# A change to a kernel

A Trainium2 kernel in Tile for eight cores. Each change is traced through the code before it is run; then its result is given, and at the end why.

## The inputs

From the reference program:

~~~python
D_MODEL = 1024
BATCH = 1
SEQ = 1024
DEPTH = 1
CHUNK = 64
CONV_WIDTH = 512
CONV_GROUPS = 8
CONV_TAPS = 3
N_HEADS = 8
HEAD_DIM = 64
ATTN_WIDTH = N_HEADS * HEAD_DIM
D_FF = 4 * D_MODEL
Q_BLOCK = 128
N_MOD = 6
EPS = 1e-6
IN_COLS = 3 * CONV_WIDTH + 3 * ATTN_WIDTH + 2 * D_MODEL
kernel_name = "hybrid_shortconv_stickbreaking_block"
_drawn_inputs = setup_float32
def setup_float32(seed: int = 0) -> dict:
    key = jax.random.key(0)
    ks = jax.random.split(key, 16)
    f32 = jnp.float32
    L, D = DEPTH, D_MODEL
    def nrm(k, shape, fan_in):
        return jax.random.normal(k, shape, f32) * (fan_in ** -0.5)
    def gain(k):
        return 1.0 + 0.05 * jax.random.normal(k, (L, D), f32)
    return {
        "x": jax.random.normal(ks[0], (BATCH, SEQ, D), f32),
        "c": jax.random.normal(ks[1], (BATCH, D), f32),
        "w_ada": nrm(ks[2], (L, D, N_MOD * D), D) * 0.5,
        "b_ada": 0.01 * jax.random.normal(ks[3], (L, N_MOD * D), f32),
        "g_pre_mix": gain(ks[4]),
        "g_post_mix": gain(ks[5]),
        "g_pre_mlp": gain(ks[6]),
        "g_post_mlp": gain(ks[7]),
        "w_in": nrm(ks[8], (L, D, IN_COLS), D),
        "conv_w": nrm(ks[9], (L, CONV_TAPS, CONV_WIDTH), CONV_TAPS),
        "w_proj_conv": nrm(ks[10], (L, CONV_WIDTH, D), CONV_WIDTH),
        "w_proj_attn": nrm(ks[11], (L, ATTN_WIDTH, D), ATTN_WIDTH),
        "w_out": nrm(ks[12], (L, D, D), D),
        "w_mlp_in": nrm(ks[13], (L, D, D_FF), D),
        "w_mlp_out": nrm(ks[14], (L, D_FF, D), D_FF),
    }
def setup_float32(seed=0):
    import zlib
    import numpy as np
    out = dict(_drawn_inputs(seed))
    spreads = {}
    factors = {'b_ada': 3.55, 'g_post_mlp': 2.777}
    for name, (base, spread) in spreads.items():
        noise = np.random.default_rng([zlib.crc32(name.encode()), seed]).standard_normal(out[name].shape)
        drawn = base * np.exp(spread * noise) if base else spread * noise
        out[name] = __import__('jax').numpy.asarray(drawn.astype(out[name].dtype))
    for name, factor in factors.items():
        out[name] = (out[name] * factor).astype(out[name].dtype)
    return out
def setup_inputs():
    return {k: jnp.asarray(v).astype(jnp.bfloat16) for k, v in setup_float32(0).items()}
~~~

## The kernel

This version passes the check below. Parts that the changes do not touch are left out, as marked.

~~~python
from contextlib import ExitStack
from concourse import mybir, bass
import concourse.tile as tile
from concourse.libnrt import PhysicalAddress, get_dma_mask_from_physical, logical_to_physical_core_id
ACT = mybir.ActivationFunctionType
ALU = mybir.AluOpType
AX = mybir.AxisListType
BF = mybir.dt.bfloat16
F32 = mybir.dt.float32
ET = mybir.EngineType
G8 = [list(range(8))]
SH = ("core_a", "core_b", "hbm")
EPS = 1e-6
NEG = 30000.0
def input_shard_spec():
    return {
        "x": (None, SH, None),
        "w_ada": (None, SH, None),
        "c": (None, SH),
        "conv_w": (None, None, SH),
        "w_mlp_in": (None, None, "hbm"),
        "w_mlp_out": (None, "hbm", None),
    }
def kernel(tc, ins, outs):
    nc = tc.nc
    x_in = ins["x"][0]
    out = outs[0][0]
    pid = nc.partition_id()
    es = ExitStack()
    with es:
        sb = es.enter_context(tc.sbuf_pool(name="sb", bufs=1))
        ps = es.enter_context(tc.psum_pool(name="ps", bufs=1))
        es1 = ExitStack()
        s1 = es1.enter_context(tc.sbuf_pool(name="s1", bufs=1))
        es.enter_context(tc.manual_schedule(engines={ET.PE, ET.Activation, ET.DVE, ET.Pool, ET.SP}))
        def mm_tile(name):
            return ps.tile([128, 512], F32, name=name, tag="mm", bufs=2)
        def zz_tile(name):
            return ps.tile([128, 512], F32, name=name, tag="zz", bufs=4)
        def tp_tile(name):
            return ps.tile([128, 8, 128], BF, name=name, tag="tp", bufs=1)
        def acc_tile(name):
            return ps.tile([128, 512], F32, name=name, tag="acc", bufs=1)
        def small(name, n=1, dt=F32):
            return sb.tile([128, n], dt, name=name)
        def slot(m):
            return 2 * (m % 4) + m // 4
        xr = s1.tile([128, 1024], BF, name="xr")
        nc.sync.dma_start(out=xr[:], in_=x_in)
        wada = s1.tile([128, 6144], BF, name="wada")
        wa_in = ins["w_ada"][0]
        cT = small("cT", 1, BF)
        nc.sync.dma_start(out=cT[:], in_=ins["c"][:, :].rearrange("b p -> p b"))
        nc.sync.dma_start(out=wada[:, 0:2048], in_=wa_in[:, 0:2048])
        epst = small("epst")
        nc.gpsimd.memset(epst[:], EPS)
        dsq = small("dsq")
        nc.scalar.activation(dsq[:], epst[:], ACT.Sqrt)
        ones = small("ones", 128, BF)
        nc.gpsimd.memset(ones[:], 1.0)
        cst = sb.tile([128, 512], BF, name="cst")
        ident = cst[:, 0:128]
        ntri = cst[:, 128:256]
        nones = cst[:, 256:384]
        maskb = cst[:, 384:512]
        nc.gpsimd.affine_select(ident, ones[:], [[-1, 128]], ALU.is_equal, 0.0, base=0, channel_multiplier=1)
        nc.gpsimd.memset(nones, -1.0)
        nc.gpsimd.affine_select(ntri, nones, [[-1, 128]], ALU.is_ge, 0.0, base=0, channel_multiplier=1)
        nc.gpsimd.memset(maskb, -NEG)
        nc.gpsimd.affine_select(maskb, maskb, [[-1, 128]], ALU.is_ge, 0.0, base=0, channel_multiplier=1)
        prm = s1.tile([128, 128], BF, name="prm")
        nc.vector.memset(prm[:], 0.0)
        prm2 = s1.tile([128, 128], BF, name="prm2")
        nc.vector.memset(prm2[:], 0.0)
        w_in = ins["w_in"][0]
        wraw = s1.tile([128, 8, 640], BF, name="wraw")
        gates = []
        def wcol(s):
            d = nc.sync.dma_start(out=wraw[:, :, 64 * s:64 * s + 64], in_=w_in[:, bass.ds(pid * 64 + 512 * s, 64)].rearrange("(k p) n -> p k n", p=128))
            while gates:
                after(d, gates.pop(), "gate")
        wcol(3)
        wcol(2)
        nc.sync.dma_start(out=prm[0:48, :], in_=ins["b_ada"][0].rearrange("(j p) -> j p", p=128))
        nc.sync.dma_start(out=prm[48:56, :], in_=ins["g_pre_mix"][0].rearrange("(j p) -> j p", p=128))
        wcol(4)
        nc.sync.dma_start(out=prm2[0:8, :], in_=ins["g_pre_mlp"][0].rearrange("(j p) -> j p", p=128))
        wcol(5)
        chain = []
        depth = [4]
        def hold():
            gates.append(nc.gpsimd.nop())
        def after(d, inst, why):
            tc.add_manual_dep(d.ins, inst.ins.name, mybir.DependencyInfo(mybir.DependencyClass.Sync, mybir.DependencyReason.DATA), reason=why)
        def bulk(dst, src):
            d = nc.sync.dma_start(out=dst, in_=src)
            while gates:
                after(d, gates.pop(), "gate")
            if len(chain) >= depth[0]:
                after(d, chain[-depth[0]], "throttle")
            chain.append(d)
        zcol = small("zcol", 128, BF)
        nc.vector.memset(zcol[:], 0.0)
        onesm = small("onesm", 128, BF)
        nc.gpsimd.memset(onesm[:], 1.0 / 128.0)
        eps2 = small("eps2")
        nc.gpsimd.memset(eps2[:], EPS * EPS)
        mgA = sb.tile([128, 9, 16], F32, name="mgA")
        mgB = sb.tile([128, 8, 32], F32, name="mgB")
        HK = [(0, 1), (1, 1), (2, 2), (4, 2), (6, 2)]
        hTq = [s1.tile([128, 8, n, 128], BF, name="hT%d" % k0) for k0, n in HK]
        def hk(k):
            i = max(i for i, (k0, n) in enumerate(HK) if k0 <= k)
            return hTq[i], k - HK[i][0]
        tG = [sb.tile([128, 8, 2, 64], BF, name="tG%d" % w) for w in range(2)]
        Ec = sb.tile([64, 8, 128], BF, name="Ec")
        Ea = sb.tile([64, 8, 128], BF, name="Ea")
        junk = s1.tile([128, 1024], BF, name="junk")
        ssh = small("ssh", 2)
        sse = small("sse")
        rsx = small("rsx")
        nc.scalar.activation(junk[:, 0:512], xr[:, 0:512], ACT.Square, scale=1.0 / 32.0, accum_out=ssh[:, 0:1])
        nc.vector.scalar_tensor_tensor(junk[:, 512:1024], xr[:, 512:1024], 1.0 / 1024.0, xr[:, 512:1024], ALU.mult, ALU.mult, accum_out=ssh[:, 1:2])
        nc.vector.tensor_scalar(sse[:], ssh[:, 1:2], EPS, None, ALU.add)
        nc.scalar.activation(rsx[:], ssh[:, 0:1], ACT.Sqrt, bias=sse[:])
        nc.vector.reciprocal(rsx[:], rsx[:])
        dg = small("dg", 128, BF)
        nc.vector.tensor_scalar(dg[:], ident, rsx[:], None, ALU.mult)
        def keep_warm(n, w=512):
            warm = acc_tile("warm")
            for _ in range(n):
                if w <= 128:
                    nc.tensor.matmul(warm[:, 0:w], lhsT=zcol[:], rhs=zcol[:, 0:w], start=True, stop=True)
                else:
                    nc.tensor.matmul(warm[:, 0:w], lhsT=ident, rhs=cst[:, 0:w], start=True, stop=True)
        keep_warm(22, 128)
        mpA = mm_tile("mpA")
        xrp = ps.tile([128, 8, 128], BF, name="xrp", tag="zz", bufs=4)
        xrT = sb.tile([128, 8, 128], BF, name="xrT")
        for k in range(8):
            nc.tensor.transpose(xrp[:, slot(k), :], xr[:, k * 128:(k + 1) * 128], ident)
        keep_warm(5, 128)
        xp = [zz_tile("xp") for _ in range(2)]
        xT = s1.tile([128, 8, 128], BF, name="xT")
        for j in range(16):
            nc.tensor.matmul(mpA[:, j:j + 1], lhsT=wada[:, j * 128:(j + 1) * 128], rhs=cT[:], start=True, stop=True)
        for k in range(8):
            nc.tensor.matmul(xp[k // 4][:, (k % 4) * 128:(k % 4 + 1) * 128], lhsT=xr[:, k * 128:(k + 1) * 128], rhs=dg[:], start=True, stop=True)
        msA = small("msA", 16)
        nc.vector.tensor_copy(msA[:], mpA[:, 0:16])
        def xevac(k0, n, eng):
            dst = xT[:, k0:k0 + n, :].rearrange("p k t -> p (k t)")
            src = xp[k0 // 4][:, (k0 % 4) * 128:(k0 % 4 + n) * 128]
            eng(dst, src)
        xevac(0, 1, nc.vector.tensor_copy)
        xevac(1, 1, nc.scalar.copy)
        xevac(2, 2, nc.vector.tensor_copy)
        xevac(4, 4, nc.scalar.copy)
        nc.scalar.copy(xrT[:], xrp[:])
        prmT_ps = mm_tile("prmT_ps")
        nc.tensor.matmul(prmT_ps[:, 0:128], lhsT=prm[:], rhs=ident, start=True, stop=True)
        prmT = small("prmT", 128)
        nc.vector.tensor_copy(prmT[:], prmT_ps[:, 0:128])
        nc.vector.tensor_copy(mgA[:, 8, 0:8], prmT_ps[:, 0:8])
        nc.vector.tensor_scalar(mgA[:, 8, 8:16], prmT_ps[:, 8:16], 1.0, None, ALU.add)
        cs = ExitStack()
        cc = cs.enter_context(tc.collective(replica_groups=G8, shared_outs=[mgA[:, 0:8, :]] + [t[:] for t in hTq] + [mgB[:], tG[0][:], tG[1][:], Ec[:], Ea[:]], sems=10))
        sA, sB, sAt, sGA, sGB = cc.sems[:5]
        sC = sB
        sX = cc.sems[5:10]
        iA = cc.remote_dma_broadcast_einops(mgA[:, 0:8, :], msA[:], remote_sem=sA, repeat="R p f -> S p R f")
        iX = [cc.remote_dma_broadcast_einops(hTq[i][:].rearrange("p r k t -> p r (k t)"), xT[:, k0:k0 + n, :].rearrange("p k t -> p (k t)"), remote_sem=sX[i], repeat="R p f -> S p R f") for i, (k0, n) in enumerate(HK)]
        hold()
        cc.wait_inc(sA, iA, acquire=[mgA[:, 0:8, :]])
        keep_warm(8)
        def mod_sum(mg, lo, n, nm):
            md = small("md" + nm, n)
            nc.vector.tensor_reduce(md[:], mg[:].rearrange("p r j -> p j r"), axis=AX.X, op=ALU.add)
            nc.vector.tensor_tensor(md[:], md[:], prmT[:, lo:lo + n], ALU.add)
            return md
        md1 = small("md1", 16)
        nc.vector.tensor_reduce(md1[:], mgA[:].rearrange("p r j -> p j r"), axis=AX.X, op=ALU.add)
        gs1 = small("gs1", 8)
        nc.vector.tensor_tensor(gs1[:], md1[:, 8:16], prmT[:, 48:56], ALU.mult)
        sh1 = small("sh1", 8, BF)
        for i in range(len(HK)):
            cc.wait_inc(sX[i], iX[i], acquire=[hTq[i][:]])
        wt = s1.tile([128, 8, 640], BF, name="wt")
        def wscale(k, lo, hi, act=False, pool=False):
            if act:
                nc.scalar.activation(wt[:, k, lo:hi], wraw[:, k, lo:hi], ACT.Copy, scale=gs1[:, k:k + 1])
            elif pool:
                nc.gpsimd.tensor_scalar(wt[:, k, lo:hi], wraw[:, k, lo:hi], gs1[:, k:k + 1], None, ALU.mult)
            else:
                nc.vector.tensor_scalar(wt[:, k, lo:hi], wraw[:, k, lo:hi], gs1[:, k:k + 1], None, ALU.mult)
        wscale(0, 128, 256)
        wscale(1, 128, 256)
        wscale(0, 256, 384, act=True)
        wscale(1, 256, 384, act=True)
        for k in range(2, 8):
            wscale(k, 128, 384, act=(k % 4 == 2))
        nc.vector.tensor_copy(sh1[:], md1[:, 0:8])
        dsp = small("dsp")
        nc.scalar.activation(dsp[:], epst[:], ACT.Softplus)
        wcol(0)
        wcol(1)
        nc.sync.dma_start(out=prm2[8:16, :], in_=ins["g_post_mix"][0].rearrange("(j p) -> j p", p=128))
        nc.sync.dma_start(out=prm2[16:24, :], in_=ins["g_post_mlp"][0].rearrange("(j p) -> j p", p=128))
        for i in range(2):
            nc.sync.dma_start(out=prm2[32:35, 64 * i:64 * i + 64], in_=ins["conv_w"][0])
        nc.sync.dma_start(out=wraw[:, :, 384:640], in_=w_in[:, bass.ds(pid * 256 + 3072, 256)].rearrange("(k p) n -> p k n", p=128))
        for q in range(4):
            bulk(wada[:, 2048 + 1024 * q:3072 + 1024 * q], wa_in[:, 2048 + 1024 * q:3072 + 1024 * q])
        wpc = sb.tile([128, 4, 1024], BF, name="wpc")
        wpa = sb.tile([128, 4, 1024], BF, name="wpa")
        wo = sb.tile([128, 8, 1024], BF, name="wo")
        for dst, nm in ((wpc, "w_proj_conv"), (wpa, "w_proj_attn")):
            for h in range(4):
                bulk(dst[:, h:h + 1, :], ins[nm][0][128 * h:128 * (h + 1), :].rearrange("(s p) n -> p s n", p=128))
        for h, n in [(0, 1), (1, 1), (2, 1), (3, 1), (4, 1), (5, 1), (6, 2)]:
            bulk(wo[:, h:h + n, :], ins["w_out"][0][128 * h:128 * (h + n), :].rearrange("(k p) n -> p k n", p=128))
        w1 = ins["w_mlp_in"][0]
        w2 = ins["w_mlp_out"][0]
        NG = 4
        wis, wos = [], []
        def load_group(g, pool, bufs):
            a = pool.tile([128, 8, 512], BF, name="wi", tag="w8", bufs=bufs)
            b = pool.tile([128, 4, 1024], BF, name="wmo", tag="w8", bufs=bufs)
            wis.append(a)
            wos.append(b)
            for h in range(4):
                bulk(a[:, 2 * h:2 * h + 2, :], w1[256 * h:256 * (h + 1), g * 512:(g + 1) * 512].rearrange("(k p) n -> p k n", p=128))
                yield
            for h in range(4):
                bulk(b[:, h:h + 1, :], w2[g * 512 + 128 * h:g * 512 + 128 * (h + 1), :].rearrange("(k p) n -> p k n", p=128))
                yield
        loads = [load_group(0, sb, 4), load_group(1, sb, 4)]
        def load(n):
            for _ in range(n):
                while loads and next(loads[0], "end") == "end":
                    loads.pop(0)
        load(6)
        bias = small("bias", 5)
        bq = small("bq")
        bg = small("bg", 2)
        def biasmm(gs):
            pb = acc_tile("pb")
            for g in gs:
                for k in range(8):
                    nc.tensor.matmul(pb[:, g:g + 1], lhsT=wraw[:, k, g * 128:(g + 1) * 128], rhs=sh1[:, k:k + 1], start=(k == 0), stop=(k == 7))
            for lo, hi in ((0, 1), (1, 3), (3, 5)):
                if lo in gs:
                    nc.vector.tensor_copy(bias[:, lo:hi], pb[:, lo:hi])
        def hx(k, c):
            t, i = hk(k)
            return t[:, 4 * c:4 * c + 4, i, :]
        def proj(p, g, c, ks):
            for k in ks:
                nc.tensor.matmul(p[:], lhsT=wt[:, k, g * 128:(g + 1) * 128], rhs=hx(k, c), start=(k == 0), stop=(k == 7))
        qT = s1.tile([128, 1024], BF, name="qT")
        nc.gpsimd.memset(qT[64:128, :], 0.0)
        kvT = s1.tile([128, 1024], BF, name="kvT")
        vN = s1.tile([128, 8, 128], BF, name="vN")
        nc.gpsimd.memset(vN[:, :, 64:128], 0.0)
        bS = s1.tile([128, 512], BF, name="bS")
        uS = s1.tile([128, 1024], BF, name="uS")
        vc = s1.tile([128, 514], BF, name="vc")
        nc.vector.memset(vc[0:64, 0:2], 0.0)
        H = [slice(0, 512), slice(512, 1024)]
        p1 = [None, None]
        p2 = [None, None]
        for c in range(2):
            mk = zz_tile if c == 0 else mm_tile
            p1[c], p2[c] = mk("p1"), mk("p2")
        for k in range(4):
            for c in range(2):
                proj(p1[c], 1, c, [k])
            for c in range(2):
                proj(p2[c], 2, c, [k])
        biasmm([1, 2])
        nc.vector.tensor_scalar(bq[:], bias[:, 1:2], 0.125, None, ALU.mult)
        for k in range(8):
            wscale(k, 0, 128, pool=True)
        for k in range(8):
            wscale(k, 384, 640, pool=True)
        def u_evac(c):
            nc.vector.tensor_scalar(uS[64:128, H[c]], p1[c][0:64, :], bias[0:64, 1:2], None, ALU.add)
        def kv_evac(c):
            nc.vector.tensor_scalar(kvT[:, H[c]], p2[c][:], bias[:, 2:3], None, ALU.add)
        for c in range(2):
            proj(p1[c], 1, c, range(4, 6))
            proj(p2[c], 2, c, range(4, 6))
        for c in range(2):
            proj(p1[c], 1, c, range(6, 8))
            nc.scalar.activation(qT[0:64, H[c]], p1[c][64:128, :], ACT.Identity, bias=bq[64:128, :], scale=0.125)
            proj(p2[c], 2, c, range(6, 8))
            kv_evac(c)
            if c == 0:
                u_evac(0)
        prmT2_ps = tp_tile("prmT2_ps")
        nc.tensor.transpose(prmT2_ps[:, 0, :], prm2[:], ident)
        prmT2 = small("prmT2", 128)
        oC = s1.tile([64, 1024], BF, name="oC")
        tg = [sb.tile([128, 8, 2, 64], BF, name="tg%d" % w) for w in range(2)]
# ... lines 305 to 308 left out
        def vN_make(c):
            vp = tp_tile("vp")
            for t in range(4 * c, 4 * c + 4):
                nc.tensor.transpose(vp[:, t, :], kvT[:, t * 128:(t + 1) * 128], ident)
            ts = slice(4 * c, 4 * c + 4)
            nc.vector.tensor_copy(vN[:, ts, 0:64], vp[:, ts, 64:128])
        mpBt = []
        mpj = list(range(32))
        def modb_mm(n):
            if not mpBt:
                mpBt.append(ps.tile([128, 512], F32, name="mpB", tag="tp", bufs=1))
            for _ in range(n):
                j = mpj.pop(0)
                nc.tensor.matmul(mpBt[0][:, j:j + 1], lhsT=wada[:, (16 + j) * 128:(17 + j) * 128], rhs=cT[:], start=True, stop=True)
        def f_modb():
            nc.vector.tensor_copy(msB[:], mpBt[0][:, 0:32])
            incs["B"] = cc.remote_dma_broadcast_einops(mgB[:], msB[:], remote_sem=sB, repeat="R p f -> S p R f")
            cc.wait_inc(sB, incs["B"] + incs["C"], acquire=[Ec[:], mgB[:]])
        p0 = [None, None]
        def f_p0(c, n):
            def run():
                if n == 0:
                    p0[c] = mm_tile("p0")
                proj(p0[c], 0, c, range(2 * n, 2 * n + 2))
            return run
        def p0_evac(c):
            P = slice(64 * c, 64 * c + 64)
            nc.vector.scalar_tensor_tensor(vc[P, 2:514], p0[c][64:128, :], bias[64:128, 0:1], uS[64:128, H[c]], ALU.add, ALU.mult)
            nc.vector.tensor_scalar(bS[P, :], p0[c][0:64, :], bias[0:64, 0:1], None, ALU.add)
        def conv_taps():
            nc.vector.tensor_copy(vc[64:128, 0:2], vc[0:64, 512:514])
            ya = s1.tile([128, 512], BF, name="ya")
            yb = s1.tile([128, 512], BF, name="yb")
            nc.vector.tensor_scalar(ya[:], vc[:, 2:514], prmT2[:, 34:35], None, ALU.mult)
            nc.vector.scalar_tensor_tensor(yb[:], vc[:, 1:513], prmT2[:, 33:34], ya[:], ALU.mult, ALU.add)
            nc.vector.scalar_tensor_tensor(ya[:], vc[:, 0:512], prmT2[:, 32:33], yb[:], ALU.mult, ALU.add)
            for c in range(2):
                P = slice(64 * c, 64 * c + 64)
                nc.vector.tensor_tensor(oC[:, H[c]], ya[P, :], bS[P, :], ALU.mult)
            incs["C"] = cc.remote_dma_broadcast_einops(Ec[:], oC[:].rearrange("p (s f) -> p s f", s=8), remote_sem=sC, rearrange="R p S f -> S p R f")
        def f_wg():
            biasmm([0, 3, 4])
            nc.vector.tensor_scalar(bg[:], bias[:, 3:5], 0.5, None, ALU.mult)
        pgs = {}
        def f_pg(w, j, n):
            def run():
                if n == 0:
                    pgs[w, j] = mm_tile("pg")
                for k in range(2 * n, 2 * n + 2):
                    t, i = hk(k)
                    nc.tensor.matmul(pgs[w, j][:], lhsT=wt[:, k, 384 + 128 * j:512 + 128 * j], rhs=t[:, :, i, 64 * w:64 * w + 64], start=(k == 0), stop=(k == 7))
                if n == 3:
                    tanhs.append((w, j))
                    if phase["exp"]:
                        flush_tanh()
            return run
        def flush_tanh():
            while tanhs:
                w, j = tanhs.pop(0)
                nc.scalar.activation(tg[w][:, :, j, :], pgs[w, j][:].rearrange("p (s t) -> p s t", s=8), ACT.Tanh, bias=bg[:, j:j + 1], scale=0.5)
        def gates_send(w):
            return cc.remote_dma_broadcast_einops(tG[w][:].rearrange("p r j t -> p r (j t)"), tg[w][:].rearrange("p s j t -> p s (j t)"), remote_sem=(sGA, sGB)[w], rearrange="R p S f -> S p R f")
        mods = []
        gs2 = small("gs2", 8)
        vcols = []
        def modvecs():
            md2 = mod_sum(mgB, 16, 32, "b")
            nc.vector.scalar_tensor_tensor(gs2[:], md2[:, 16:24], 1.0, prmT2[:, 0:8], ALU.add, ALU.mult)
            for lo, gcol, sc in ((0, 8, 0.5), (24, 16, 1.0)):
                v = small("v%d" % gcol, 8)
                nc.vector.scalar_tensor_tensor(v[:].rearrange("p (i h) -> p h i", h=2), md2[:, lo:lo + 8].rearrange("p (h i) -> p h i", h=2), sc, prmT2[:, gcol:gcol + 8].rearrange("p (h i) -> p h i", h=2), ALU.mult, ALU.mult)
                vcols.append(v)
            mods.append(md2)
        fillers = [f_p0(c, n) for c in range(2) for n in range(4)]
        fillers += [f_pg(w, j, n) for w in range(2) for j in range(2) for n in range(4)]
        def fill(n):
            for _ in range(n):
                if fillers:
                    fillers.pop(0)()
        sp, Ss, zs, ats, po = {}, {}, {}, {}, {}
        oS = s1.tile([64, 1024], BF, name="oS")
        def qlo(i, c):
            return max(0, 128 * (i - 4 * c))
        def zt(i, c):
            p = zz_tile("pz")
            lo = qlo(i, c)
            diag = i >= 4 * c
            nc.tensor.matmul(p[:, lo:512], lhsT=kvT[:, i * 128:(i + 1) * 128], rhs=qT[:, c * 512 + lo:(c + 1) * 512], start=True, stop=not diag)
            if diag:
                nc.tensor.matmul(p[:, lo:lo + 128], lhsT=ident, rhs=maskb, start=False, stop=True)
            s = s1.tile([128, 512], BF, name="sp", tag="sp", bufs=8)
            nc.scalar.activation(s[:, lo:512], p[:, lo:512], ACT.Softplus)
# ... lines 401 to 404 left out
            elif i < last - 1:
                S = s1.tile([128, 512], BF, name="S", tag="S", bufs=6)
                l1, l2 = qlo(i + 1, c), qlo(i + 2, c)
                if l2 > l1:
                    nc.vector.tensor_copy(S[:, l1:l2], sp[i + 1, c][:, l1:l2])
                nc.vector.tensor_tensor(S[:, l2:512], Ss[i + 1, c][:, l2:512], sp[i + 1, c][:, l2:512], ALU.add)
                Ss[i, c] = S
        def tri(i, c):
            p = zs[i, c]
            lo = qlo(i, c)
            last = 4 * c + 3
            nc.tensor.matmul(p[:, lo:512], lhsT=ntri, rhs=sp[i, c][:, lo:512], start=False, stop=(i == last), skip_group_check=True)
            if i < last:
                l1 = qlo(i + 1, c)
                nc.tensor.matmul(p[:, l1:512], lhsT=nones, rhs=Ss[i, c][:, l1:512], start=False, stop=True, skip_group_check=True)
            a = s1.tile([128, 512], BF, name="aT", tag="aT", bufs=4)
            nc.scalar.activation(a[:, lo:512], p[:, lo:512], ACT.Exp)
            ats[i, c] = a
        def av(i, c):
            lo = qlo(i, c)
            if i == 4 * c + 3:
                po[c] = acc_tile("po")
            nc.tensor.matmul(po[c][:, lo:512], lhsT=vN[:, i, :], rhs=ats[i, c][:, lo:512], start=(i == 4 * c + 3), stop=(i == 0), skip_group_check=True)
            if i == 0:
                nc.vector.tensor_copy(oS[:, H[c]], po[c][0:64, :])
# ... lines 430 to 432 left out
        def exp_on(on):
            phase["exp"] = on
            if on:
                flush_tanh()
# ... lines 437 to 448 left out
        fill(2)
        for n, (t, u) in enumerate(zip(P1, P2)):
            av(*t)
            zt(*u)
# ... lines 453 to 458 left out
        fill(2)
        for n, (t, u) in enumerate(zip(P2, P3)):
            modb_mm(4)
            av(*t)
# ... lines 463 to 466 left out
        for t in P3[:2]:
            tri(*t)
        exp_on(True)
        for t in P3[2:]:
            tri(*t)
        fill(4)
        modvecs()
        Ec2 = sb.tile([128, 4, 128], BF, name="Ec2")
        Ea2 = sb.tile([128, 4, 128], BF, name="Ea2")
        def pair_sum(e2, e):
            ev = e[:].rearrange("p (s two) f -> p s two f", two=2)
            for h in range(2):
                nc.vector.tensor_copy(e2[64 * h:64 * h + 64], ev[:, :, h, :])
        pair_sum(Ec2, Ec)
        for t in P3:
            av(*t)
        iAt = cc.remote_dma_broadcast_einops(Ea[:], oS[:].rearrange("p (s f) -> p s f", s=8), remote_sem=sAt, rearrange="R p S f -> S p R f")
        iGA = gates_send(0)
        hold()
        load(100)
        shx = sb.tile([128, 8, 64], BF, name="shx")
        gsx = sb.tile([128, 8, 64], BF, name="gsx")
        nc.gpsimd.tensor_copy(shx[:].rearrange("p (i h) t -> p i h t", h=2), mods[0][:, 8:16].rearrange("p (h i) -> p i h", h=2).unsqueeze(3).to_broadcast([128, 4, 2, 64]))
        nc.gpsimd.tensor_copy(gsx[:].rearrange("p (i h) t -> p i h t", h=2), gs2[:].rearrange("p (h i) -> p i h", h=2).unsqueeze(3).to_broadcast([128, 4, 2, 64]))
        cc.wait_inc(sGA, iGA, acquire=[tG[0][:]])
        cc.wait_inc(sAt, iAt, acquire=[Ea[:]])
        def wk(name, dt=F32, n=512):
            return sb.tile([128, n], dt, name=name, tag=name, bufs=1)
        def m3(ap):
            return ap.rearrange("p (m t) -> p m t", t=64)
        def colb(v, lo, n):
            return v[:, lo:lo + n].unsqueeze(2).to_broadcast([128, n, 64])
        def rowb(v, n):
            return v[:, 0:64].unsqueeze(1).to_broadcast([128, n, 64])
        def ymm(E, wgt, w):
            p = zz_tile("py")
            for m in range(8):
                for q in range(4):
                    nc.tensor.matmul(p[:, m * 64:(m + 1) * 64], lhsT=wgt[:, q, m * 128:(m + 1) * 128], rhs=E[:, q, 64 * w:64 * w + 64], start=(q == 0), stop=(q == 3))
            return p
        def gate(w, i):
            return tG[w][:, 4 * i:4 * i + 4, :, :].rearrange("p r j t -> p (r j) t")
        m1, mT, pm, sqA, sqX, um, st, x1T, gx, h2T, sd, es_, e4, Ds = ({} for _ in range(14))
        HH = [slice(0, 256), slice(256, 512)]
        def merge_c(w, p):
            m1[w] = wk("m1", BF)
            nc.vector.scalar_tensor_tensor(m3(m1[w][:]), gate(w, 0), 1.0, m3(p[:]), ALU.add, ALU.mult)
        def merge_a(w, p):
            m2 = wk("m2", BF)
            mT[w] = wk("mT", BF)
            for h in range(2):
                nc.vector.scalar_tensor_tensor(m3(m2[:, HH[h]]), gate(w, 1)[:, 4 * h:4 * h + 4, :], 1.0, m3(p[:, HH[h]]), ALU.add, ALU.mult)
            for h in range(2):
                nc.vector.tensor_tensor(mT[w][:, HH[h]], m1[w][:, HH[h]], m2[:, HH[h]], ALU.add)
        def wout(w):
            pm[w] = [zz_tile("pm"), zz_tile("pm")]
            for m in (0, 4, 1, 5, 2, 6, 3, 7):
                for k in range(8):
                    s_ = slot(m)
                    nc.tensor.matmul(pm[w][s_ // 4][:, (s_ % 4) * 64:(s_ % 4 + 1) * 64], lhsT=wo[:, k, m * 128:(m + 1) * 128], rhs=mT[w][:, k * 64:(k + 1) * 64], start=(k == 0), stop=(k == 7))
        def c1(w):
            sqA[w] = wk("sqA%d" % w, BF)
            um[w] = wk("um", BF)
            for h in range(2):
                nc.scalar.activation(sqA[w][:, HH[h]], pm[w][h][:, 0:256], ACT.Square, scale=0.5 / 32.0)
                nc.vector.tensor_tensor(m3(um[w][:, HH[h]]), m3(pm[w][h][:, 0:256]), colb(vcols[0], 4 * h, 4), ALU.mult)
        def stat(w, q, extra=None, hook=None):
            st[w] = acc_tile("st")
            for m in range(8):
                if hook is not None and m % 4 == 0:
                    hook(m // 4)
                nc.tensor.matmul(st[w][:, 0:64], lhsT=ones[:], rhs=q[:, m * 64:(m + 1) * 64], start=(m == 0), stop=(m == 7 and extra is None))
            if extra is not None:
                nc.tensor.matmul(st[w][:, 0:64], lhsT=onesm[:], rhs=extra[:], start=False, stop=True)
        def dup(t):
            return t[:].rearrange("p (two t) -> p two t", two=2)
        def stdup(w):
            return st[w][:, 0:64].unsqueeze(1).to_broadcast([128, 2, 64])
        def c3a(w):
            sd[w] = small("sd%d" % w, 128, BF)
            es_[w] = small("es%d" % w, 64, BF)
            nc.scalar.activation(dup(sd[w]), stdup(w), ACT.Sqrt, bias=epst[:])
            nc.scalar.activation(es_[w][:], st[w][:, 0:64], ACT.Identity, bias=eps2[:], scale=EPS)
        def c3(w):
            t = wk("xs", BF)
            x1T[w] = wk("x1T%d" % w, BF)
            sqX[w] = wk("sqX%d" % w, BF)
            for h in range(2):
                nc.vector.tensor_tensor(m3(t[:, HH[h]]), xrT[:, 4 * h:4 * h + 4, 64 * w:64 * w + 64], rowb(sd[w], 4), ALU.mult)
            for h in range(2):
                nc.vector.tensor_tensor(m3(x1T[w][:, HH[h]]), m3(t[:, HH[h]]), m3(um[w][:, HH[h]]), ALU.add)
                nc.scalar.activation(sqX[w][:, HH[h]], x1T[w][:, HH[h]], ACT.Square, scale=1.0 / 32.0)
        def c3g(w):
            gx[w] = wk("gx", BF)
            nc.vector.tensor_tensor(m3(gx[w][:]), m3(x1T[w][:]), gsx[:], ALU.mult)
        def c5(w):
            D = small("D%d" % w, 128, BF)
            Ds[w] = D
            nc.scalar.activation(dup(D), stdup(w), ACT.Sqrt)
            t = wk("xs", BF)
            h2T[w] = wk("h2T%d" % w, BF)
            for h in range(2):
                nc.vector.tensor_tensor(m3(t[:, HH[h]]), shx[:, 4 * h:4 * h + 4, :], rowb(D, 4), ALU.mult)
            for h in range(2):
                nc.vector.tensor_tensor(m3(h2T[w][:, HH[h]]), m3(t[:, HH[h]]), m3(gx[w][:, HH[h]]), ALU.add)
        def sqrt_table():
            nc.scalar.activation(dsq[:], epst[:], ACT.Sqrt)
        x1n = [sb.tile([128, 512], BF, name="x1n%d" % w) for w in range(2)]
        nat = {}
        def natural(w):
            nat[w] = tp_tile("tx")
            def hook(h):
                if h == 0:
                    for i in range(4):
                        nc.tensor.transpose(nat[w][:, i, :], x1T[w][:, i * 128:(i + 1) * 128], ident)
            return hook
        def natural_evac(w):
            stn = acc_tile("stn")
            for i, v in enumerate((sd[w], Ds[w])):
                nc.tensor.matmul(stn[:, i:i + 1], lhsT=v[:], rhs=onesm[:, 0:1], start=True, stop=True)
            sn = small("sn%d" % w, 2)
            e4[w] = small("e4%d" % w)
            nc.vector.reciprocal(sn[:, 0:1], stn[:, 0:1])
            nc.vector.tensor_copy(sn[:, 1:2], stn[:, 1:2])
            nc.vector.tensor_tensor(sn[:, 1:2], sn[:, 1:2], sn[:, 1:2], ALU.mult)
            nc.vector.scalar_tensor_tensor(e4[w][:], sn[:, 1:2], EPS, sn[:, 1:2], ALU.mult, ALU.mult)
            nc.scalar.activation(x1n[w][:], nat[w][:, 0:4, :].rearrange("p m t -> p (m t)"), ACT.Copy, scale=sn[:, 0:1])
# ... lines 594 to 606 left out
        pyaB = ymm(Ea2, wpa, 1)
        cc.wait_inc(sGB, iGB, acquire=[tG[1][:]])
        cs.close()
        es1.close()
        s2 = es.enter_context(tc.sbuf_pool(name="s2", bufs=1, reuse_waits="tile"))
        load(100)
        loads.extend(load_group(g, s2, 4) for g in range(2, NG))
        load(100)
        fin = [s2.tile([128, 8, 512], BF, name="fin%d" % i) for i in range(2)]
        h2P = [s2.tile([128, 512], BF, name="h2P%d" % i) for i in range(2)]
        FR = [s2.tile([128, 512], BF, name="FR%d" % i) for i in range(2)]
        FS = [s2.tile([128, 512], BF, name="FS%d" % i) for i in range(2)]
        cf = es.enter_context(tc.collective(replica_groups=G8, shared_outs=[f[:] for f in h2P + FR + fin], sems=10))
        def pair_inc():
            incs_ = set()
            for r in range(8):
                a_ = logical_to_physical_core_id(r, 0, trn_type="TRN2")
                b_ = logical_to_physical_core_id(r ^ 1, 0, trn_type="TRN2")
                incs_.add(bin(get_dma_mask_from_physical(a_, b_)).count("1"))
            assert len(incs_) == 1
            return incs_.pop()
        def pair_send(dst, src, sem):
            for arm in tc.SwitchCoreId([ET.Pool], n=256):
                me = arm.logical % 8
                mate = logical_to_physical_core_id(arm.logical - me + (me ^ 1), arm.pa.node_id, trn_type="TRN2")
                tgt = PhysicalAddress.from_phys(mate)
                cf.remote_dma(dst[:], src[:], remote_sem=sem, pid=tgt.pnc, routing_id=tgt.rid, dma_engine_mask=get_dma_mask_from_physical(arm.pa.phys, tgt.phys))
        def pair_wait(dst, sem):
            cf.wait_inc(sem, pair_inc(), acquire=[dst[:]])
        c3a(0)
        merge_c(1, pycB)
        c3(0)
        PTM = (5, 3)
# ... lines 640 to 649 left out
        def hsrc(w):
            return {"a": h2T, "b": h2T, "p": h2P, "q": h2P}[w]["apbq".index(w) // 2]
        def mlp_in(g, w):
            p = zz_tile("pff")
            for j in range(4):
                for k in range(8):
                    nc.tensor.matmul(p[:, j * 64:(j + 1) * 64], lhsT=wis[g][:, k, j * 128:(j + 1) * 128], rhs=hsrc(w)[:, slot(k) * 64:(slot(k) + 1) * 64], start=(k == 0), stop=(k == 7))
            rl = s2.tile([128, 256], BF, name="rl", tag="rl", bufs=2)
            nc.scalar.activation(rl[:], p[:, 0:256], ACT.Relu)
            f = s2.tile([128, 256], BF, name="ff", tag="ff", bufs=5)
            nc.vector.tensor_tensor(f[:], rl[:], rl[:], ALU.mult)
            ffs[g, w] = f
        def ptc(w, m):
            m = slot(m)
            if w in "pq":
                return pT[w][0][:, m * 64:(m + 1) * 64]
            b, i = (0, m) if m < PTM[0] else (1, m - PTM[0])
            return pT[w][b][:, i * 64:(i + 1) * 64]
        def mlp_out(g, w):
            f = ffs[g, w]
            firsts = (0,) if w in "pq" else (0, PTM[0])
            for m in (0, 4, 1, 5, 2, 6, 3, 7):
                for j in range(4):
                    nc.tensor.matmul(ptc(w, m), lhsT=wos[g][:, j, m * 128:(m + 1) * 128], rhs=f[:, j * 64:(j + 1) * 64], start=(g == 0 and j == 0 and slot(m) in firsts), stop=(g == NG - 1 and j == 3), skip_group_check=True)
        def partial_send(w):
            i = "pq".index(w)
            p = pT.pop(w)[0]
            nc.vector.tensor_copy(FS[i][:, 0:256], p[:, 0:256])
            nc.scalar.copy(FS[i][:, 256:512], p[:, 256:512])
            pair_send(FR[i], FS[i], cf.sems[2 + i])
        def inject(w):
            i = "ab".index(w)
            pair_wait(FR[i], cf.sems[2 + i])
            n = 64 * PTM[0]
            nc.tensor.matmul(pT[w][0][:, 0:n], lhsT=ident, rhs=FR[i][:, 0:n], start=False, stop=True, skip_group_check=True)
            nc.tensor.matmul(pT[w][1][:, 0:512 - n], lhsT=ident, rhs=FR[i][:, n:512], start=False, stop=True, skip_group_check=True)
# ... lines 686 to 689 left out
        def inject_dve():
            pair_wait(FR[0], cf.sems[2])
            n = 64 * PTM[0]
            sm_ = s2.tile([128, 512], BF, name="sumA")
            nc.vector.tensor_tensor(sm_[:, 0:n], pT["a"][0][:, 0:n], FR[0][:, 0:n], ALU.add)
            nc.vector.tensor_tensor(sm_[:, n:512], pT["a"][1][:, 0:512 - n], FR[0][:, n:512], ALU.add)
            summed.append(sm_)
        def tail_evac(w):
            sqT[w] = s2.tile([128, 9, 64], BF, name="sqT", tag="sqT", bufs=2)
            oU[w] = s2.tile([128, 8, 64], BF, name="oU", tag="oU", bufs=2)
            R = (slice(0, PTM[0]), slice(PTM[0], 8))
            def src(b):
                if w == 0:
                    return summed[0][:].rearrange("p (m t) -> p m t", t=64)[:, R[b], :]
                return pT["ab"[w]][b][:, 0:64 * PTM[b]].rearrange("p (m t) -> p m t", t=64)
            def sq_(b):
                nc.scalar.activation(sqT[w][:, R[b], :], src(b), ACT.Square, scale=1.0 / 32.0)
            def ou_(b):
                nc.vector.tensor_tensor(oU[w][:, R[b], :], src(b), vcols[1][:, R[b]].unsqueeze(2).to_broadcast([128, PTM[b], 64]), ALU.mult)
# ... lines 709 to 713 left out
        def tail_send(w):
            st = acc_tile("st")
            tpt = tp_tile("tpt")
            def tr(i):
                nc.tensor.transpose(tpt[:, i, :], oU[w][:, 2 * i:2 * i + 2, :].rearrange("p s t -> p (s t)"), ident)
            def sm(s_, n):
                nc.tensor.matmul(st[:, 0:1], lhsT=sqT[w][:, s_:s_ + 2, :].rearrange("p s t -> p (s t)"), rhs=ones[:, 0:1], start=(n == 0), stop=(n == 7))
# ... lines 721 to 729 left out
            Q = [slice(0, 256), slice(256, 512)]
# ... lines 731 to 735 left out
            W = slice(64 * w, 64 * w + 64)
            HP = [slice(0, 64), slice(64, 128)]
            for arm in tc.SwitchCoreId([ET.Pool, ET.SP], n=256):
# ... lines 739 to 743 left out
                if me == 0:
# ... lines 745 to 747 left out
                    for i, (q, h) in enumerate(pcs):
                        cf.wait_inc(cf.sems[s0 + i], inc, acquire=[f[HP[h], first:8, q]])
                        nc.sync.dma_start(out=outr[W, first:8, 512 * h + q.start:512 * h + q.stop], in_=f[HP[h], first:8, q])
                else:
                    for i, (q, h) in enumerate(pcs):
                        cf.remote_dma(f[HP[h], me, q], f[HP[h], 0, q], remote_sem=cf.sems[s0 + i], pid=tgt.pnc, routing_id=tgt.rid, dma_engine_mask=mask)
        A, B = 0, 1
        def stats1():
            stat(1, sqA[1])
            c3a(1)
            c3(1)
            c3g(1)
        def stats2():
            stat(1, sqX[1], es_[1], natural(1))
            c5(1)
            pair_send(h2P[1], h2T[1], cf.sems[1])
        def evac_a():
            tail_evac(A)
            for f in fin:
                nc.vector.memset(f[:, 0, 0:2], 0.0)
        ops = {
            "s1": stats1,
            "s2": stats2,
            "n1": lambda: natural_evac(1),
            "wp": lambda: pair_wait(h2P[0], cf.sems[0]),
            "wq": lambda: pair_wait(h2P[1], cf.sems[1]),
            "sp": lambda: partial_send("p"),
            "sq": lambda: partial_send("q"),
# ... lines 776 to 795 left out
~~~

## The check

Each version is built for the chip and then run in the instruction-level simulator with its race detector on. The run must end, and the outputs must be finite and agree with the reference within bounds. A version can fail by a data race, a semaphore race, a deadlock, NaN or inf, wrong values, a read of memory that it has not written, or a refusal by the build. The simulator fills memory that was never written with NaN and refuses most reads of bytes that still belong to an earlier tile. Tile gives a tile its slot at its first write; tiles of one tag take their slots in the order in which the code first writes them, while other ready work may be reordered; a deadlock over slots is found when the kernel is built. The race detector takes semaphore waits and drains, with what follows from them, as order. Queue order serves between TensorE's matmuls and transposes, except in the row-tile case below; on another engine it does not order a compute instruction's write after an earlier compute instruction's read, whatever the distance. It also counts as data races, when nothing orders them, two engines on one PSUM bank and 32-partition quadrant, reads included; two matmuls from different row tiles of one tiling mode into one bank and quadrant; and two Pool instructions in which different Q7 cores both read or both write the same 16 partitions, the cores being counted from each operand's start partition. A wait on an engine's compute instruction covers its earlier compute instructions. Most reads of SBUF or PSUM bytes last written under another tensor's name are refused, padding included.

## Change 1, to the kernel above

~~~diff
--- before.py
+++ after.py
@@ -51,7 +51,16 @@
         wa_in = ins["w_ada"][0]
         cT = small("cT", 1, BF)
         nc.sync.dma_start(out=cT[:], in_=ins["c"][:, :].rearrange("b p -> p b"))
-        nc.sync.dma_start(out=wada[:, 0:2048], in_=wa_in[:, 0:2048])
+        nc.sync.dma_start(out=wada[:, 1024:2048], in_=wa_in[:, 1024:2048])
+        w_in = ins["w_in"][0]
+        wraw = s1.tile([128, 8, 640], BF, name="wraw")
+        gates = []
+        def wcol(s, eng=None):
+            d = (eng or nc.sync).dma_start(out=wraw[:, :, 64 * s:64 * s + 64], in_=w_in[:, bass.ds(pid * 64 + 512 * s, 64)].rearrange("(k p) n -> p k n", p=128))
+            while gates:
+                after(d, gates.pop(), "gate")
+        wcol(3, nc.scalar)
+        wcol(2, nc.scalar)
         epst = small("epst")
         nc.gpsimd.memset(epst[:], EPS)
         dsq = small("dsq")
@@ -72,15 +81,6 @@
         nc.vector.memset(prm[:], 0.0)
         prm2 = s1.tile([128, 128], BF, name="prm2")
         nc.vector.memset(prm2[:], 0.0)
-        w_in = ins["w_in"][0]
-        wraw = s1.tile([128, 8, 640], BF, name="wraw")
-        gates = []
-        def wcol(s):
-            d = nc.sync.dma_start(out=wraw[:, :, 64 * s:64 * s + 64], in_=w_in[:, bass.ds(pid * 64 + 512 * s, 64)].rearrange("(k p) n -> p k n", p=128))
-            while gates:
-                after(d, gates.pop(), "gate")
-        wcol(3)
-        wcol(2)
         nc.sync.dma_start(out=prm[0:48, :], in_=ins["b_ada"][0].rearrange("(j p) -> j p", p=128))
         nc.sync.dma_start(out=prm[48:56, :], in_=ins["g_pre_mix"][0].rearrange("(j p) -> j p", p=128))
         wcol(4)
@@ -105,9 +105,10 @@
         nc.gpsimd.memset(onesm[:], 1.0 / 128.0)
         eps2 = small("eps2")
         nc.gpsimd.memset(eps2[:], EPS * EPS)
-        mgA = sb.tile([128, 9, 16], F32, name="mgA")
+        mgA = sb.tile([128, 9, 8], F32, name="mgA")
+        mgS = sb.tile([128, 9, 8], F32, name="mgS")
         mgB = sb.tile([128, 8, 32], F32, name="mgB")
-        HK = [(0, 1), (1, 1), (2, 2), (4, 2), (6, 2)]
+        HK = [(0, 1), (1, 1), (2, 1), (3, 1), (4, 2), (6, 2)]
         hTq = [s1.tile([128, 8, n, 128], BF, name="hT%d" % k0) for k0, n in HK]
         def hk(k):
             i = max(i for i, (k0, n) in enumerate(HK) if k0 <= k)
@@ -124,8 +125,9 @@
         nc.vector.tensor_scalar(sse[:], ssh[:, 1:2], EPS, None, ALU.add)
         nc.scalar.activation(rsx[:], ssh[:, 0:1], ACT.Sqrt, bias=sse[:])
         nc.vector.reciprocal(rsx[:], rsx[:])
+        mpA = mm_tile("mpA")
+        msA = small("msA", 16)
         dg = small("dg", 128, BF)
-        nc.vector.tensor_scalar(dg[:], ident, rsx[:], None, ALU.mult)
         def keep_warm(n, w=512):
             warm = acc_tile("warm")
             for _ in range(n):
@@ -134,20 +136,19 @@
                 else:
                     nc.tensor.matmul(warm[:, 0:w], lhsT=ident, rhs=cst[:, 0:w], start=True, stop=True)
         keep_warm(22, 128)
-        mpA = mm_tile("mpA")
         xrp = ps.tile([128, 8, 128], BF, name="xrp", tag="zz", bufs=4)
         xrT = sb.tile([128, 8, 128], BF, name="xrT")
         for k in range(8):
             nc.tensor.transpose(xrp[:, slot(k), :], xr[:, k * 128:(k + 1) * 128], ident)
-        keep_warm(5, 128)
+        for j in range(8, 16):
+            nc.tensor.matmul(mpA[:, j:j + 1], lhsT=wada[:, j * 128:(j + 1) * 128], rhs=cT[:], start=True, stop=True)
+        nc.vector.tensor_scalar(dg[:], ident, rsx[:], None, ALU.mult)
+        nc.vector.tensor_copy(msA[:, 8:16], mpA[:, 8:16])
+        keep_warm(3, 128)
         xp = [zz_tile("xp") for _ in range(2)]
         xT = s1.tile([128, 8, 128], BF, name="xT")
-        for j in range(16):
-            nc.tensor.matmul(mpA[:, j:j + 1], lhsT=wada[:, j * 128:(j + 1) * 128], rhs=cT[:], start=True, stop=True)
         for k in range(8):
             nc.tensor.matmul(xp[k // 4][:, (k % 4) * 128:(k % 4 + 1) * 128], lhsT=xr[:, k * 128:(k + 1) * 128], rhs=dg[:], start=True, stop=True)
-        msA = small("msA", 16)
-        nc.vector.tensor_copy(msA[:], mpA[:, 0:16])
         def xevac(k0, n, eng):
             dst = xT[:, k0:k0 + n, :].rearrange("p k t -> p (k t)")
             src = xp[k0 // 4][:, (k0 % 4) * 128:(k0 % 4 + n) * 128]
@@ -161,16 +162,25 @@
         nc.tensor.matmul(prmT_ps[:, 0:128], lhsT=prm[:], rhs=ident, start=True, stop=True)
         prmT = small("prmT", 128)
         nc.vector.tensor_copy(prmT[:], prmT_ps[:, 0:128])
-        nc.vector.tensor_copy(mgA[:, 8, 0:8], prmT_ps[:, 0:8])
-        nc.vector.tensor_scalar(mgA[:, 8, 8:16], prmT_ps[:, 8:16], 1.0, None, ALU.add)
+        nc.vector.tensor_scalar(mgA[:, 8, :], prmT_ps[:, 8:16], 1.0, None, ALU.add)
+        nc.vector.tensor_copy(mgS[:, 8, :], prmT_ps[:, 0:8])
         cs = ExitStack()
-        cc = cs.enter_context(tc.collective(replica_groups=G8, shared_outs=[mgA[:, 0:8, :]] + [t[:] for t in hTq] + [mgB[:], tG[0][:], tG[1][:], Ec[:], Ea[:]], sems=10))
-        sA, sB, sAt, sGA, sGB = cc.sems[:5]
+        cc = cs.enter_context(tc.collective(replica_groups=G8, shared_outs=[mgA[:, 0:8, :], mgS[:, 0:8, :]] + [t[:] for t in hTq] + [mgB[:], tG[0][:], tG[1][:], Ec[:], Ea[:]], sems=12))
+        sA, sB, sAt, sGA, sGB, sS = cc.sems[:6]
         sC = sB
-        sX = cc.sems[5:10]
-        iA = cc.remote_dma_broadcast_einops(mgA[:, 0:8, :], msA[:], remote_sem=sA, repeat="R p f -> S p R f")
-        iX = [cc.remote_dma_broadcast_einops(hTq[i][:].rearrange("p r k t -> p r (k t)"), xT[:, k0:k0 + n, :].rearrange("p k t -> p (k t)"), remote_sem=sX[i], repeat="R p f -> S p R f") for i, (k0, n) in enumerate(HK)]
+        sX = cc.sems[6:12]
+        iA = cc.remote_dma_broadcast_einops(mgA[:, 0:8, :], msA[:, 8:16], remote_sem=sA, repeat="R p f -> S p R f")
+        iX = []
+        def xsend(i):
+            k0, n = HK[i]
+            iX.append(cc.remote_dma_broadcast_einops(hTq[i][:].rearrange("p r k t -> p r (k t)"), xT[:, k0:k0 + n, :].rearrange("p k t -> p (k t)"), remote_sem=sX[i], repeat="R p f -> S p R f"))
+        xsend(0)
+        xsend(1)
         hold()
+        wsh = nc.sync.dma_start(out=wada[:, 0:1024], in_=wa_in[:, 0:1024])
+        after(wsh, gates.pop(), "gate")
+        for i in range(2, 5):
+            xsend(i)
         cc.wait_inc(sA, iA, acquire=[mgA[:, 0:8, :]])
         keep_warm(8)
         def mod_sum(mg, lo, n, nm):
@@ -178,13 +188,29 @@
             nc.vector.tensor_reduce(md[:], mg[:].rearrange("p r j -> p j r"), axis=AX.X, op=ALU.add)
             nc.vector.tensor_tensor(md[:], md[:], prmT[:, lo:lo + n], ALU.add)
             return md
-        md1 = small("md1", 16)
+        md1 = small("md1", 8)
         nc.vector.tensor_reduce(md1[:], mgA[:].rearrange("p r j -> p j r"), axis=AX.X, op=ALU.add)
         gs1 = small("gs1", 8)
-        nc.vector.tensor_tensor(gs1[:], md1[:, 8:16], prmT[:, 48:56], ALU.mult)
+        nc.vector.tensor_tensor(gs1[:], md1[:], prmT[:, 48:56], ALU.mult)
         sh1 = small("sh1", 8, BF)
-        for i in range(len(HK)):
+        mdS = small("mdS", 8)
+        for i in range(3):
             cc.wait_inc(sX[i], iX[i], acquire=[hTq[i][:]])
+        def shift_send():
+            mpS = acc_tile("mpS")
+            for j in range(8):
+                nc.tensor.matmul(mpS[:, j:j + 1], lhsT=wada[:, j * 128:(j + 1) * 128], rhs=cT[:], start=True, stop=True)
+            nc.vector.tensor_copy(msA[:, 0:8], mpS[:, 0:8])
+            iS = cc.remote_dma_broadcast_einops(mgS[:, 0:8, :], msA[:, 0:8], remote_sem=sS, repeat="R p f -> S p R f")
+            xsend(5)
+            hold()
+            for i in range(3, 5):
+                cc.wait_inc(sX[i], iX[i], acquire=[hTq[i][:]])
+            cc.wait_inc(sS, iS, acquire=[mgS[:, 0:8, :]])
+            cc.wait_inc(sX[5], iX[5], acquire=[hTq[5][:]])
+            nc.vector.tensor_reduce(mdS[:], mgS[:].rearrange("p r j -> p j r"), axis=AX.X, op=ALU.add)
+            nc.vector.tensor_copy(sh1[:], mdS[:])
+            late_loads()
         wt = s1.tile([128, 8, 640], BF, name="wt")
         def wscale(k, lo, hi, act=False, pool=False):
             if act:
@@ -199,30 +225,16 @@
         wscale(1, 256, 384, act=True)
         for k in range(2, 8):
             wscale(k, 128, 384, act=(k % 4 == 2))
-        nc.vector.tensor_copy(sh1[:], md1[:, 0:8])
         dsp = small("dsp")
         nc.scalar.activation(dsp[:], epst[:], ACT.Softplus)
-        wcol(0)
-        wcol(1)
-        nc.sync.dma_start(out=prm2[8:16, :], in_=ins["g_post_mix"][0].rearrange("(j p) -> j p", p=128))
-        nc.sync.dma_start(out=prm2[16:24, :], in_=ins["g_post_mlp"][0].rearrange("(j p) -> j p", p=128))
-        for i in range(2):
-            nc.sync.dma_start(out=prm2[32:35, 64 * i:64 * i + 64], in_=ins["conv_w"][0])
-        nc.sync.dma_start(out=wraw[:, :, 384:640], in_=w_in[:, bass.ds(pid * 256 + 3072, 256)].rearrange("(k p) n -> p k n", p=128))
-        for q in range(4):
-            bulk(wada[:, 2048 + 1024 * q:3072 + 1024 * q], wa_in[:, 2048 + 1024 * q:3072 + 1024 * q])
         wpc = sb.tile([128, 4, 1024], BF, name="wpc")
         wpa = sb.tile([128, 4, 1024], BF, name="wpa")
         wo = sb.tile([128, 8, 1024], BF, name="wo")
-        for dst, nm in ((wpc, "w_proj_conv"), (wpa, "w_proj_attn")):
-            for h in range(4):
-                bulk(dst[:, h:h + 1, :], ins[nm][0][128 * h:128 * (h + 1), :].rearrange("(s p) n -> p s n", p=128))
-        for h, n in [(0, 1), (1, 1), (2, 1), (3, 1), (4, 1), (5, 1), (6, 2)]:
-            bulk(wo[:, h:h + n, :], ins["w_out"][0][128 * h:128 * (h + n), :].rearrange("(k p) n -> p k n", p=128))
         w1 = ins["w_mlp_in"][0]
         w2 = ins["w_mlp_out"][0]
         NG = 4
         wis, wos = [], []
+        loads = []
         def load_group(g, pool, bufs):
             a = pool.tile([128, 8, 512], BF, name="wi", tag="w8", bufs=bufs)
             b = pool.tile([128, 4, 1024], BF, name="wmo", tag="w8", bufs=bufs)
@@ -234,12 +246,27 @@
             for h in range(4):
                 bulk(b[:, h:h + 1, :], w2[g * 512 + 128 * h:g * 512 + 128 * (h + 1), :].rearrange("(k p) n -> p k n", p=128))
                 yield
-        loads = [load_group(0, sb, 4), load_group(1, sb, 4)]
         def load(n):
             for _ in range(n):
                 while loads and next(loads[0], "end") == "end":
                     loads.pop(0)
-        load(6)
+        def late_loads():
+            wcol(0)
+            wcol(1)
+            nc.sync.dma_start(out=prm2[8:16, :], in_=ins["g_post_mix"][0].rearrange("(j p) -> j p", p=128))
+            nc.sync.dma_start(out=prm2[16:24, :], in_=ins["g_post_mlp"][0].rearrange("(j p) -> j p", p=128))
+            for i in range(2):
+                nc.sync.dma_start(out=prm2[32:35, 64 * i:64 * i + 64], in_=ins["conv_w"][0])
+            nc.sync.dma_start(out=wraw[:, :, 384:640], in_=w_in[:, bass.ds(pid * 256 + 3072, 256)].rearrange("(k p) n -> p k n", p=128))
+            for q in range(4):
+                bulk(wada[:, 2048 + 1024 * q:3072 + 1024 * q], wa_in[:, 2048 + 1024 * q:3072 + 1024 * q])
+            for dst, nm in ((wpc, "w_proj_conv"), (wpa, "w_proj_attn")):
+                for h in range(4):
+                    bulk(dst[:, h:h + 1, :], ins[nm][0][128 * h:128 * (h + 1), :].rearrange("(s p) n -> p s n", p=128))
+            for h, n in [(0, 1), (1, 1), (2, 1), (3, 1), (4, 1), (5, 1), (6, 2)]:
+                bulk(wo[:, h:h + n, :], ins["w_out"][0][128 * h:128 * (h + n), :].rearrange("(k p) n -> p k n", p=128))
+            loads.extend([load_group(0, sb, 4), load_group(1, sb, 4)])
+            load(6)
         bias = small("bias", 5)
         bq = small("bq")
         bg = small("bg", 2)
@@ -277,8 +304,8 @@
                 proj(p1[c], 1, c, [k])
             for c in range(2):
                 proj(p2[c], 2, c, [k])
-        biasmm([1, 2])
-        nc.vector.tensor_scalar(bq[:], bias[:, 1:2], 0.125, None, ALU.mult)
+            if k == 2:
+                shift_send()
         for k in range(8):
             wscale(k, 0, 128, pool=True)
         for k in range(8):
@@ -290,6 +317,8 @@
         for c in range(2):
             proj(p1[c], 1, c, range(4, 6))
             proj(p2[c], 2, c, range(4, 6))
+        biasmm([1, 2])
+        nc.vector.tensor_scalar(bq[:], bias[:, 1:2], 0.125, None, ALU.mult)
         for c in range(2):
             proj(p1[c], 1, c, range(6, 8))
             nc.scalar.activation(qT[0:64, H[c]], p1[c][64:128, :], ACT.Identity, bias=bq[64:128, :], scale=0.125)
~~~

### Trace

1. Hunks in order.
 - Load: `wada` is fetched only at 1024:2048. `wraw`, `gates` and `wcol` move up. `wcol(3)` and `wcol(2)` issue from `nc.scalar`.
 - The old `wcol` block is removed.
 - `mgA` becomes [128,9,8]. `mgS` is new. `HK` has 6 entries.
 - `mpA` and `msA` are made earlier. The `dg` write moves after the j = 8..15 matmuls. `msA[:, 8:16]` is copied early.
 - Row 8 is split over `mgA` and `mgS`; 12 semaphores; `xsend`; gated load `wsh`; sends 2..4.
 - `md1` shrinks, `mdS` is added, and waits 0..2 stay. `shift_send` holds the remaining waits.
 - Late loads go into `late_loads`; `loads` starts empty.
 - `shift_send` is called at k == 2. `biasmm([1, 2])` and `bq` move after the k = 4,5 projections.

2. Names. Does the early `wcol` call `after` before it exists? `gates` is empty at `wcol(3, nc.scalar)`, so `while gates` does not run, and `after` is defined before `hold()` first appends. `late_loads` uses `bulk`, `wpc`, `wpa`, `wo`, `load_group` and `load`. All are bound before the loop reaches k == 2. `loads` is one list, later extended, so `load(6)` sees two generators. Closed.

3. ACT as issuer of `wcol`. A plain bf16 DMA from ACT is HWDGE, legal by the Trainium skill's DMA page, with no cast and no transpose. The offset uses `pid`, from `nc.partition_id()`, formerly used on SP only; whether its value exists on ACT is not printed. The call names no engine, and the expression is ordinary address arithmetic. The bytes are `wraw` columns 192:256 and 128:192, disjoint from SP's 256:384. Nothing earlier writes `wraw`.

4. `wada` and `mpA`. j = 8..15 reads columns 1024:2048, exactly the loaded half. `msA[:, 8:16]` reads `mpA[:, 8:16]`, the eight written columns; `mpA[:, 0:8]` is never written and never read. Each column is a single start/stop matmul; a later start clears bits but not data. The `mm` tag's first writes are `mpA`, then `prmT_ps`, then the c = 1 pair; with two bufs, `mpA` is freed by the copy and `prmT_ps` by the DVE readers, as each precedes the next need.

5. Does DVE order now block PE? DVE does `dg`, then the `msA` copy that waits on `mpA`. PE does transposes, `mpA`, three warm matmuls, then `xp`, which needs `dg`. `dg` needs `rsx` and `ident` only. `mpA` needs only DMAs ahead on SP. No cycle.

6. Modulation values. `mgA` rows 0..7 receive msA 8:16, and row 8 is `prmT_ps[:, 8:16]` + 1. The sum over 9 rows gives 1 + scale, and `gs1` multiplies by `prmT[:, 48:56]`. `mgS` row 8 is `prmT_ps[:, 0:8]`; `mdS` is the shift, copied to `sh1`. This equals the old `md1[:, 0:8]`. All 9 rows are written: eight by broadcast, one by DVE, under the names read. Shapes [128,8,8] match a per-core [128,8].

7. Semaphores. `cc.sems[:6]` names indices 0..5, `sX` is 6..11: six for six `HK` entries, twelve in all. `sS` is index 5, not in `sX`. Each `sX[i]` and `sS` gets one broadcast and one wait. `sC = sB` keeps its combined wait. No different increments can meet a new wait.

8. First gate. Pool order: iA, x0, x1, nop, x2, x3, x4, wait sA, waits sX 0..2. SP issues `wsh` after the nop. Does anything ahead of the nop need a DMA behind `wsh` on SP? iA needs `wada` 1024:2048 and `cT`; x0 and x1 need `xr` and `ident`. The `prm` load for row 8 also precedes `wsh`, as do `wcol(4)` and `wcol(5)`. No cycle. `gates.pop()` empties the list, so no later DMA picks the nop up.

9. Middle wait, k = 2. `hk(2)` gives index 2, whose wait is in `for i in range(3)`; k = 0 and 1 likewise. The wt slices are scaled earlier from `gs1`. `shift_send` then does eight matmuls over `wada` 0:1024, written by `wsh`; PE waits on that DMA through the tile dependency. `mpS` is of tag `acc`, bufs 1: its predecessor `warm` is written on PE only and precedes it.

10. Cross-core deadlock? Every core sends iA and x0..x4 before any Pool wait. Reaching iS needs only those arrivals plus local work. Every core sends iS and x5 before the waits for x3, x4, sS and x5. So no core waits on a send that sits behind a peer's equal wait. Before iS, DVE must copy `msA[:, 0:8]`; DVE ahead of it has the reduce on sA and the `wscale` work, fed by `wraw` loads already issued. Closed.

11. Does the `msA[:, 0:8]` write race with the iA send? iA reads bytes 32..63 of each partition; the new copy writes bytes 0..31. Disjoint. `wada` 0:1024 has no other writer, and `xT` is not rewritten before `xsend(5)`.

12. k = 3 reads `hTq[3]`; k = 4,5 `hTq[4]`; k = 6,7 `hTq[5]`. Waits for 3, 4 and 5 all stand in `shift_send`, written before the k = 3 matmuls, each with `acquire=`. The removed loop over `len(HK)` thus loses no wait.

13. Late loads. The second `hold()` nop is taken by `wcol(0)`. Readers of the late bytes come after: pool `wscale(k, 0, 128)` and `wscale(k, 384, 640)`, the `prm2` transpose, `modb_mm` on `wada` 2048 up. None sits before `late_loads()`. `biasmm([1, 2])` reads `wraw` 128:384, loaded early, and `sh1`, written in `shift_send`.

14. `biasmm` placement. `pb` follows `mpS` in `acc`; its first write waits for the DVE copy of `mpS`, already earlier on DVE. DVE's read and PE's next write to that bank are ordered by the slot release. `bias[:, 1:2]`, `bias[:, 2:3]` and `bq` are first read at the k = 6,7 loop, after both writes. `u_evac` and `kv_evac` are defined earlier but called there.

15. Space. `mgS` adds 288 B and `mgA` loses 288; `mdS` adds 32 and `md1` loses 32; the split hT tile keeps 4096 B. Net zero. PSUM tags are unchanged, 2 + 4 + 1 + 1 = 8 banks.

16. Weighing. Lines 305 to 308 are left out, but nothing changed depends on them visibly. The riskiest new access is the k = 3 projection's read of `hTq[3]`, closed by `for i in range(3, 5): cc.wait_inc(sX[i], ...)` ahead of it; the residual doubt is `pid` on ACT. The forecast is a pass.

Verdict before the run: it passes the check (chance of passing: 80 in 100).

### Result

The version passed the check.

## Why change 1 passed

A near version deadlocked:

~~~text
concourse.bass_interp.DeadlockException: Deadlock detected!
Tile p2_303 (needed by I-307, InstMatmult from kernel.py::285) is waiting for a slot of tag 'mm' of pool 'ps' (bufs=2); all of that tag's slots are held by mpA_170, p1_302.
If the tiles on a line above must be live at the same time, raise bufs= for their tag or give some of them another tag.
Core 0, ins I-308, InstMatmult from kernel.py::285 deadlocked waiting for instruction I-307, InstMatmult from kernel.py::285 to start in instruction I-308
Core 0, ins I-309, InstMatmult from kernel.py::285 deadlocked waiting for instruction I-308, InstMatmult from kernel.py::285 to start in instruction I-309
[cut]
~~~

From that version to this one:

~~~diff
--- before.py
+++ after.py
@@ -198,7 +198,8 @@
             cc.wait_inc(sX[i], iX[i], acquire=[hTq[i][:]])
         def shift_send():
+            mpS = acc_tile("mpS")
             for j in range(8):
-                nc.tensor.matmul(mpA[:, j:j + 1], lhsT=wada[:, j * 128:(j + 1) * 128], rhs=cT[:], start=True, stop=True)
-            nc.vector.tensor_copy(msA[:, 0:8], mpA[:, 0:8])
+                nc.tensor.matmul(mpS[:, j:j + 1], lhsT=wada[:, j * 128:(j + 1) * 128], rhs=cT[:], start=True, stop=True)
+            nc.vector.tensor_copy(msA[:, 0:8], mpS[:, 0:8])
             iS = cc.remote_dma_broadcast_einops(mgS[:, 0:8, :], msA[:, 0:8], remote_sem=sS, repeat="R p f -> S p R f")
             xsend(5)
~~~

The risky place is the two-slot `mm` tag. Its tiles are first written in the order `mpA`, `prmT_ps`, then `p1` and `p2` of c = 1. With `bufs=2`, `p1` and `p2` of c = 1, live together, need both slots, so `mpA` must see its last use before the first c = 1 `p2` matmul at k = 0.

Here it does. The matmuls for j = 8..15 and `nc.vector.tensor_copy(msA[:, 8:16], mpA[:, 8:16])` are its only uses and stand early. The late shift matmuls write `mpS = acc_tile("mpS")` instead. The `acc` tag has one slot, and its earlier tile `warm` is written only by earlier TensorE work. `pb` follows after the DVE copy of `mpS`.

In the near version `shift_send` wrote and read `mpA` again, called at `if k == 2`. The message shows it: `p2_303` waits for tag `mm`, held by `mpA_170` and `p1_302`. I-307 is the matmul needing that tile for its first write, which the code places in `proj` at k = 0. `mpA` could be released only after shift matmuls that come behind I-307 on TensorE, hence the cycle. The deciding rules are the tag sharing of `bufs` slots, the first-write order, and the written order that `tc.manual_schedule` fixes on TensorE. The kernel before the change was protected by reading all of `mpA` in `nc.vector.tensor_copy(msA[:], mpA[:, 0:16])` before those tiles.

On a chip. No chip run of this version is shown, and a pass in the simulator leaves that open.

The trace in hindsight. Step 4 decided it, with `mpA` freed by its copy before the c = 1 pair; step 9 covered `mpS` in `acc`.

Step 8 is false in "wait sA, waits sX 0..2" as Pool work. `cc.wait_inc` by default executes nothing and holds no engine; later accesses to the `acquire=` buffers wait. Step 10 is false for the same reason in "before any Pool wait" and "before the waits": there is no such Pool wait, so the sends are not held by it.

Step 14 is false in saying `bias[:, 1:2]` is "first read at the k = 6,7 loop": the `bq` line reads it just after `biasmm([1, 2])`.

The pass settles, for build and simulator, the doubt in step 3 about `pid` on ACT. No step rested on left-out lines.

To carry over. When a change moves part of a tile's work later, check whether that tile keeps a slot of its tag which earlier-issued work on the same engine needs; count the tag's slots in first-write order.
